# A change to a kernel

A Trainium2 kernel in Tile. Each change is traced through the code before it is run; then its result is given, and at the end why.

## The inputs

From the reference program:

~~~python
D_MODEL = 1024
BATCH = 1
SEQ = 256
DEPTH = 2
CHUNK = 64
N_BRANCH = 3
POOL_GROUPS = 4
POOL_GW = 128
POOL_W = POOL_GROUPS * POOL_GW
POOL_WINDOWS = (2, 4, 8, 16)
ML_HEADS = 4
ML_DH = 128
ML_W = ML_HEADS * ML_DH
CONV_W = 4
FOX_HEADS = 8
FOX_DH = 64
FOX_W = FOX_HEADS * FOX_DH
Q_BLOCK = 128
D_FF = 2816
N_EXPERTS = 8
TOP_K = 2
D_FF_EXPERT = 3584
MOE_BLOCK = 128
NORM_EPS = 1e-6
IN_SIZES = (POOL_W, ML_W, ML_W, ML_W, ML_W, ML_HEADS, ML_HEADS, FOX_W, FOX_W, FOX_W, FOX_HEADS, N_BRANCH * D_MODEL)
IN_W = sum(IN_SIZES)
N_DENSE = (DEPTH + 1) // 2
N_MOE = DEPTH // 2
DEPTH_2 = 1
HEAD_DIM = 64
RWKV_HEADS = 6
RWKV_W = RWKV_HEADS * HEAD_DIM
D_DECAY_LORA = 64
D_AAA_LORA = 64
D_GATE_LORA = 128
RWKV_SPLITS = (RWKV_W, RWKV_W, RWKV_W, D_DECAY_LORA, D_AAA_LORA, D_GATE_LORA)
RWKV_COLS = sum(RWKV_SPLITS)
GN_EPS = 64e-5
NSA_Q_HEADS = 6
NSA_KV_GROUPS = 2
NSA_Q_PER_KV = NSA_Q_HEADS // NSA_KV_GROUPS
NSA_W = NSA_Q_HEADS * HEAD_DIM
NSA_N_BRANCH = 3
CMP_LEN = 32
def setup_inputs(seed=0):
    out = dict(first_inputs(seed))
    for name, value in second_inputs(seed + 1).items():
        if name != "x":
            out[name + "_2"] = value
    return out
def setup_inputs(seed=0):
    import zlib
    import numpy as np
    out = dict(_drawn_inputs(seed))
    spreads = {}
    factors = {'ml_b_i': 64.0,
     'post_mix_norm_2': 3.577,
     'pre_ffn_norm_2': 3.566,
     'post_ffn_norm_2': 18.462,
     'rw_k_k_2': 27.071,
     'rw_k_a_2': 4.239,
     'rw_gn_w_2': 4.492,
     'rw_gn_b_2': 5.612,
     'cmp_pe_k_2': 64.0,
     'cmp_pe_v_2': 8.0,
     's5_lam_re_2': 64.0,
     's5_lam_im_2': 26.096,
     's5_log_dt_2': 27.136,
     's5_b_re_2': 37.088,
     's5_b_im_2': 36.808,
     's5_c_re_2': 35.6,
     's5_c_im_2': 36.2,
     'conv_b_2': 3.63,
     'ple_norm_2': 35.787}
    for name, (base, spread) in spreads.items():
        noise = np.random.default_rng([zlib.crc32(name.encode()), seed]).standard_normal(out[name].shape)
        drawn = base * np.exp(spread * noise) if base else spread * noise
        out[name] = __import__('jax').numpy.asarray(drawn.astype(out[name].dtype))
    for name, factor in factors.items():
        out[name] = (out[name] * factor).astype(out[name].dtype)
    return out
~~~

## The kernel

This version passes the check below. Parts that the changes do not touch are left out, as marked.

~~~python
import math
from contextlib import ExitStack, contextmanager
import numpy as np
import concourse.bass as bass
import concourse.tile as tile
from concourse import mybir
from concourse._compat import with_exitstack
F32 = mybir.dt.float32
F32R = mybir.dt.float32r
I32 = mybir.dt.int32
U32 = mybir.dt.uint32
U8 = mybir.dt.uint8
# ... lines 13 to 15 left out
P = 128
T = 256
D = 1024
EPS = 1e-6
BIG = 1e30
NT1 = 10
NRAW, NHL, NW = 3, 2, 6
MIX_UNITS = (1, 2, 3, 4, 5, 6, 0, 7, 8, 9, 10)
# ... lines 24 to 26 left out
        self.at = {}
        self.parts = []
        self.n = 0
    def add(self, name, a):
        a = np.asarray(a, np.float32)
        a = a.reshape(a.shape[0], -1)
        if a.shape[0] < P:
            a = np.concatenate([a, np.zeros((P - a.shape[0], a.shape[1]), np.float32)], 0)
        self.at[name] = (self.n, a.shape[1])
        self.parts.append(a)
        self.n += a.shape[1]
    def array(self):
        return np.ascontiguousarray(np.concatenate(self.parts, 1))
def cols_of(v):
    return np.asarray(v).reshape(-1, P).T
# ... lines 42 to 50 left out
class Seen:
    def __init__(self, ctx, tc, aps, at):
        self.ctx, self.tc, self.nc, self.aps = ctx, tc, tc.nc, aps
        self.at = at
        self.sets = {}
        self.early = []
        self.n = 0
        nc = self.nc
        e = ctx.enter_context
# ... lines 60 to 66 stand in the diff
        self.constants("c0", self.cst)
        self.ident = self.col("ident")
        self.mhalf = self.cst.tile([P, 16], F32, name="mhalf")
        nc.gpsimd.memset(self.mhalf, -0.5)
    @contextmanager
# ... lines 72 to 86 stand in the diff
        (queue or self.nc.scalar).dma_start(t, a)
        self.sets[name] = t
    def name(self, s):
        self.n += 1
        return f"{s}_{self.n}"
    def col(self, name, rows=slice(0, P)):
        rows = slice(0, rows) if isinstance(rows, int) else rows
        where, o, n = self.at[name]
        return self.sets[where][rows, o : o + n]
    def psA(self, shape):
        return self.ps.tile(shape, F32, tag="A", bufs=self.banks["A"], name=self.name("A"))
    def psB(self, shape):
        return self.ps.tile(shape, F32, tag="B", bufs=self.banks["B"], name=self.name("B"))
    def psN(self, shape):
        return self.ps.tile(shape, F32, tag="N", bufs=self.banks["N"], name=self.name("N"))
    def ahead(self, aps):
        for ap in aps:
            raw = self.slot("raw", 2048, F32)
            self.nc.sync.dma_start(raw, ap)
            self.early.append(raw)
    def unit(self, ap, n=2048, own=False):
        nc = self.nc
        place = self.own_slot if own else self.slot
        if self.early and not own:
            raw = self.early.pop(0)
        else:
            raw = place("raw", n, F32)
# ... lines 114 to 121 stand in the diff
    def own_slot(self, tag, n, dt):
        return self.act.tile([P, n], dt, tag=tag + "+", bufs=self.more[tag], name=self.name(tag))
    def slot(self, tag, n, dt):
        base, more = self.depth[tag][0], self.more.get(tag, 0)
        i = self.depth[tag][1]
        self.depth[tag][1] = (i + 1) % (base + more)
        pool, t, b = (self.ring, tag, base) if i < base else (self.act, tag + "+", more)
        return pool.tile([P, n], dt, tag=t, bufs=b, name=self.name(tag))
# ... lines 130 to 147 left out
        for k, tb in order:
# ... lines 149 to 157 left out
    def rstd(self, ss, n, count, eps):
        nc = self.nc
        r = self.act.tile([P, n], F32, tag=f"rstd{n}", bufs=4, name=self.name("rstd"))
        nc.gpsimd.tensor_scalar(r, ss, 1.0 / count, eps, op0=ALU.mult, op1=ALU.add)
        nc.gpsimd.tensor_tensor(r, r, self.mhalf[:, 0:n], op=ALU.pow)
        return r
    def sumsq(self, out, x, junk):
        nc = self.nc
        nc.vector.scalar_tensor_tensor(junk, x, 1.0, x, op0=ALU.mult, op1=ALU.mult, accum_out=out)
    def meansq(self, out, src):
        j = self.act.tile([P, 512], F32, tag=self.junk[0], bufs=self.junk[1], name=self.name("sqj"))
        for i in range(0, src.shape[-1], 512):
            n = i // 512
            self.nc.scalar.activation(j, src[:, i : i + 512], AF.Square, scale=D**-0.5, accum_out=out[:, n : n + 1])
    def halves(self, tag="msq"):
        t = self.cst.tile([P, 2, 2], F32, tag=tag, bufs=2, name=self.name(tag))
        return t
    def rms(self, m):
        r = self.cst.tile([P, 1], F32, tag="rms", bufs=8, name=self.name("rms"))
        self.nc.vector.tensor_scalar(r, m[:, 0:1], EPS, m[:, 1:2], op0=ALU.add, op1=ALU.add)
        self.nc.gpsimd.tensor_tensor(r, r, self.mhalf[:, 0:1], op=ALU.pow)
        return r
# ... lines 180 to 183 left out
    def make_T(self, src, nk, gain=None, tag="xT", bufs=1):
        hl = self.act.tile([P, 2, nk, T], F32R, tag=tag, bufs=bufs, name=self.name(tag))
        self.fill_T(hl, src, range(nk), gain)
        return hl[:, 0], hl[:, 1]
    def fill_T(self, hl, src, ks, gain=None):
        nc = self.nc
        hi, lo = hl[:, 0], hl[:, 1]
        for k0 in ks[::2]:
            ps = self.psB([P, 2, T])
# ... lines 193 to 195 left out
            if gain is None or isinstance(gain, float):
                g = 1.0 if gain is None else gain
                h, q, l = hi[:, k0 : k0 + 2], ps, lo[:, k0 : k0 + 2]
                nc.scalar.activation(h, q, AF.Copy, scale=g)
                nc.vector.scalar_tensor_tensor(l, q, g, h.bitcast(F32), op0=ALU.mult, op1=ALU.subtract)
            else:
                for k in (k0, k0 + 1):
                    h, q, l = hi[:, k], ps[:, k - k0], lo[:, k]
# ... lines 204 to 217 stand in the diff
        ws = A[f"ws{l}"]
        xs = A[f"xs{l}"]
        br = A[f"br{l}"]
        wo = A[f"wo{l}"]
        def tile_(shape, tag, dt=F32, bufs=1):
            return act.tile(shape, dt, tag=tag, bufs=bufs, name=self.name(tag))
# ... lines 224 to 226 left out
        hT = self.norm_T(x, self.col(f"mix_g{l}"), msq)
# ... lines 228 to 230 left out
        nc.vector.tensor_tensor(wgl, wgs, wgh.bitcast(F32), op=ALU.subtract)
        gp = self.psB([36, T])
        for k in range(8):
            self.mm3(gp, wgh[:, k], wgl[:, k], hT[0][:, k], hT[1][:, k], k == 0, k == 7)
# ... lines 235 to 262 left out
        for tb in range(2):
# ... lines 264 to 275 left out
        for tb in range(2):
            nc.vector.tensor_copy(fv[tb], o[tb])
        selc = tile_([12, 12, P], "selc", F32R)
        for h0, n, v in ((0, 4, 1.0), (4, 8, -8.0)):
            rows = self.ident[0:12, h0 : h0 + n].unsqueeze(2).to_broadcast([12, n, P])
# ... lines 281 to 301 left out
        def rows(i, step, put):
            outs = [self.psA([P, 512]) for _ in range(2)]
            for kh in range(2):
                self.xs_unit(self.unit(xs[i + kh]), hT, 4 * kh, outs, kh == 0, kh == 1)
                if step is not None:
                    next(step, None)
            for tb in range(2):
                put(tb, outs[tb])
        def put_pool(tb, o):
            nc.scalar.copy(pu[tb], o)
        def put_v(tb, o):
            nc.gpsimd.memset(mv[tb][:, :, P : P + 4], 1.0)
            nc.scalar.copy(mv[tb][:, :, 0:P], o.rearrange("p (h d) -> p h d", h=4))
# ... lines 315 to 318 left out
        def gate(i, nb, step=None):
            def put(tb, o):
                g = tile_([P, 512], "gt", bufs=8)
# ... lines 322 to 328 stand in the diff
            if step is not None:
                next(step, None)
            c = slice(nb * 512, nb * 512 + 512)
            for tb in range(2):
                g = gates[i, nb, tb]
                if (nb, tb) not in done[0]:
                    done[0].add((nb, tb))
                    nc.vector.scalar_tensor_tensor(mg[tb][:, c], g, 1.0, o[tb], op0=ALU.add, op1=ALU.mult)
                else:
                    nc.vector.scalar_tensor_tensor(g, g, 1.0, o[tb], op0=ALU.add, op1=ALU.mult)
                    e = nc.vector if last else nc.gpsimd
                    e.tensor_tensor(mg[tb][:, c], mg[tb][:, c], g, op=ALU.add)
# ... lines 341 to 343 left out
        rows(4, fox_steps, put_pool)
# ... lines 345 to 349 left out
        for _ in fox_steps:
# ... lines 351 to 357 left out
        for _ in ml_steps:
# ... lines 359 to 366 left out
        for _ in pool_steps:
# ... lines 368 to 371 left out
        mT = tile_([P, 2, 8, T], "xT", F32R)
# ... lines 373 to 376 left out
        msq = self.halves()
# ... lines 378 to 382 left out
    def fox(self, fqk, fv, Fh, selc, out, tile_):
# ... lines 384 to 403 left out
        def values(h, ps, fsum):
# ... lines 405 to 409 left out
            pT = tile_([P, 3, P], "pT", bufs=2)
# ... lines 411 to 417 left out
        prev = None
        for h in range(8):
# ... lines 420 to 422 left out
            prev = now
# ... lines 424 to 426 left out
    def mlstm(self, mqk, mv, mo, Mh, selc, acol, em, tile_):
# ... lines 428 to 447 left out
        def values(h, pt):
# ... lines 449 to 458 left out
            ss = tile_([P, 2], "m_ss", bufs=2)
# ... lines 460 to 468 left out
        prev = None
        for h in range(4):
# ... lines 471 to 473 left out
            prev = now
# ... lines 475 to 477 left out
    def pooled(self, pu, wgrp, scale, y, tile_):
# ... lines 479 to 493 left out
        prev = None
        for g in range(4):
# ... lines 496 to 498 left out
            prev = now
# ... lines 500 to 502 left out
    def ffn(self, x, msq, beside=iter(())):
        nc = self.nc
        gu, dn = self.aps["ffgu"], self.aps["ffdn"]
        hT = self.norm_T(x, self.col("ffn_g0"), msq)
# ... lines 507 to 527 left out
        msq = self.halves()
        for tb in range(2):
# ... lines 530 to 532 left out
    def split(self, a):
# ... lines 534 to 536 left out
        nc.scalar.copy(ah, a)
        nc.vector.tensor_tensor(al, a, ah.bitcast(F32), op=ALU.subtract)
        return ah, al
    def down(self, ab, w, acc, start, stop):
# ... lines 541 to 544 left out
        for k, tb in order:
            s = slice(tb * P, tb * P + P)
            for cb in range(2):
                c = slice(cb * 512, cb * 512 + 512)
                self.mm3(acc[tb][cb], ah[:, k, s], al[:, k, s], wh[:, k, c], wl[:, k, c], start and k == 0, stop and k == 1)
    def moe(self, x, msq, coming=()):
        nc, act = self.nc, self.act
        gain = self.col("ffn_g1")
        def tile_(shape, tag, dt=F32, bufs=1):
            return act.tile(shape, dt, tag=tag, bufs=bufs, name=self.name(tag))
# ... lines 555 to 561 stand in the diff
        hT = self.make_T(xn, 8, gain)
        xnh = tile_([P, 2, D], "xnh", F32R)
        xnl = tile_([P, 2, D], "xnl", F32R)
        for tb in range(2):
            nc.scalar.copy(xnh[:, tb], xn[tb])
            nc.vector.tensor_tensor(xnl[:, tb], xn[tb], xnh[:, tb].bitcast(F32), op=ALU.subtract)
# ... lines 568 to 570 left out
        nc.vector.tensor_tensor(wrs[:, :, 1], wr, wrs[:, :, 0].bitcast(F32), op=ALU.subtract)
# ... lines 572 to 575 left out
        lp = self.psB([16, T])
        for k in range(8):
            nc.tensor.matmul(lp, wrs[:, k].rearrange("p a e -> p (a e)"), hT[0][:, k], start=k == 0, stop=False)
            nc.tensor.matmul(lp, wrz[:, k].rearrange("p a e -> p (a e)"), hT[1][:, k], start=False, stop=k == 7)
        lT = tile_([16, T], "r_lT")
        nc.scalar.copy(lT, lp)
        ps = self.psB([P, 2, 2, 8])
        for tb in range(2):
# ... lines 584 to 590 left out
        for tb in range(2):
# ... lines 592 to 599 left out
        A = tile_(E2, "rA")
        nc.vector.tensor_tensor(A, o1, o2, op=ALU.add)
        before, ones = self.col("before"), self.col("ones")
        pos = tile_(E2, "pos")
        ps = self.psB(E2)
# ... lines 605 to 607 left out
        nc.vector.scalar_tensor_tensor(pos, ps, 1.0, A, op0=ALU.add, op1=ALU.mult)
# ... lines 609 to 619 left out
        ps = self.psB([P, 8])
        for tb in range(2):
            nc.tensor.matmul(ps, ones[:, 0:P], A[:, tb], start=tb == 0, stop=tb == 1)
        cm = tile_([P, 1], "cm")
        nc.vector.tensor_reduce(cm, ps, axis=AX.X, op=ALU.max)
        cmi = tile_([P, 1], "cmi", I32)
        nc.vector.tensor_copy(cmi, cm)
        iota = self.col("iota")
        W = self.aps["moe"]
        def choose(pcol, first):
            S = tile_([P, 2, P], "S", F32R, bufs=2)
            for tb in range(2):
                nc.vector.tensor_scalar(S[:, tb], iota[:, first : first + P], pcol[tb], None, op0=ALU.is_equal)
            ps = self.psB([P, 2, P])
            for tb in range(2):
                nc.tensor.transpose(ps[:, tb], S[:, tb].bitcast(F32), self.ident)
            ST = tile_([P, 2, P], "ST", F32R, bufs=2)
# ... lines 637 to 643 stand in the diff
                    nc.tensor.matmul(ps, S[:, tb], v[:, tb, c], start=i == 0, stop=i == 3)
                nc.scalar.copy(xr[:, c], ps)
            return xr
        def turn(src, tag, n, gain=None):
            xT = tile_([P, 2, n, P], tag, F32R, bufs=2)
            for k0 in range(0, n, 4):
                ps = self.psB([P, 4, P])
                for k in range(4):
                    nc.tensor.transpose(ps[:, k], src[:, (k0 + k) * P : (k0 + k) * P + P], self.ident)
                if gain is None:
                    q = slice(k0, k0 + 4)
                    nc.scalar.copy(xT[:, 0, q], ps)
                    nc.vector.tensor_tensor(xT[:, 1, q], ps, xT[:, 0, q].bitcast(F32), op=ALU.subtract)
                else:
                    for k in range(4):
                        q, g = k0 + k, gain[:, k0 + k : k0 + k + 1]
                        nc.scalar.activation(xT[:, 0, q], ps[:, k], AF.Copy, scale=g)
                        nc.vector.scalar_tensor_tensor(xT[:, 1, q], ps[:, k], g, xT[:, 0, q].bitcast(F32), op0=ALU.mult, op1=ALU.subtract)
            return xT
        def up(xg, unit, m):
            o = self.psA([P, 512])
            for kh in range(2):
# ... lines 666 to 668 left out
                for k in range(4):
                    q = 4 * kh + k
                    self.mm3(o, xg[:, 0, q], xg[:, 1, q], wh[:, k], wl[:, k], q == 0, q == 7)
# ... lines 672 to 677 left out
        def down(aT, unit, acc, start, stop):
            for kh in range(2):
# ... lines 680 to 682 left out
                for k in range(2):
                    q = 2 * kh + k
# ... lines 685 to 691 stand in the diff
                nc.vector.tensor_tensor(ol[:, c], acc[cb], oh[:, c].bitcast(F32), op=ALU.subtract)
            return oh, ol
        def give(oh, ol, ST, gcol):
            for tb in range(2):
                for c in halves():
                    ps = self.psB([P, 512])
                    nc.tensor.matmul(ps, ST[:, tb], oh[:, c], start=True, stop=False)
# ... lines 699 to 706 left out
        S, ST = chosen(0)
        STs, xg = {0: ST}, {0: turn(gather(S), "xg", 8, gain)}
# ... lines 709 to 711 left out
        for i, (e, c) in enumerate(steps):
            if e + 1 < 8:
                if c == 1:
                    S, STs[e + 1] = chosen(e + 1)
                elif c == 2:
                    xr = gather(S)
                elif c == 3:
                    xg[e + 1] = turn(xr, "xg", 8, gain)
            more = i + 1 < len(steps)
            if more:
                ne, nch = steps[i + 1]
                u = unit_of(ne, nch)
                g = up(xg[ne], u, 0)
# ... lines 725 to 728 left out
            if more:
                a = gated(g, up(xg[ne], u, 1))
            if c == 0:
                acc = [self.psB([P, 512]) for _ in range(2)]
            down(aT, unit_of(e, c), acc, c == 0, c == NCH - 1)
            if c == NCH - 1:
# ... lines 735 to 741 stand in the diff
                pe = tile_([P, 2], "pe")
                ge = tile_([P, 2], "ge")
                nc.vector.tensor_copy(pe, pos[:, :, bass.ds(e, 1)])
                nc.vector.tensor_copy(ge, G[:, :, bass.ds(e, 1)])
                S, ST = choose([pe[:, tb : tb + 1] for tb in range(2)], P)
                xe = turn(gather(S), "xg", 8, gain)
                acc = [self.psB([P, 512]) for _ in range(2)]
                for c in range(NCH):
                    unit = lambda j, c=c: self.unit(W[bass.ds(e * (6 * NCH) + (6 * c + j), 1)].rearrange("u p n -> p (u n)"), own=True)
                    a = gated(up(xe, unit, 0), up(xe, unit, 1))
# ... lines 752 to 773 stand in the diff
        kT = tile_([P, 2, T], "kT")
        uT = tile_([P, 2, T], "uT")
        nc.gpsimd.memset(kc[:, :, 2], 0.0)
        nc.gpsimd.tensor_copy(kc[:, 0, 2, 0:32:2], col("pe_k"))
        nc.gpsimd.tensor_copy(kc[:, 1, 2, 0:32:2], col("pe_v"))
        def project(u):
            ps = self.psA([P, 2, T])
            self.ws_unit(self.unit(ws[u]), hT, ps)
            for fb in range(2):
                b = 2 * u + fb - 2
                z = ps[:, fb]
                if b < 0:
                    nc.scalar.copy(uT[:, b + 2], z)
                elif b < 11:
                    nc.scalar.activation(zs[:, b], z, AF.Copy, scale=omu[:, b : b + 1])
                    nc.vector.scalar_tensor_tensor(zs[:, b, 1:T], z[:, 0 : T - 1], mu[:, b : b + 1], zs[:, b, 1:T], op0=ALU.mult, op1=ALU.add)
                elif b < 14:
                    nc.scalar.copy(qT[:, b - 11], z)
# ... lines 792 to 804 left out
        ps = [self.psA([P, 288]) for _ in range(2)]
        for kh in range(2):
# ... lines 807 to 809 left out
            for k in range(4):
                q = 4 * kh + k
                for tb in range(2):
                    s = slice(tb * P, tb * P + P)
                    self.mm3(ps[tb], hT[0][:, q, s], hT[1][:, q, s], wh[:, k], wl[:, k], q == 0, q == 7)
        for tb in range(2):
            nc.scalar.copy(vw[tb][:, 0:T], ps[tb][:, 0:T])
            nc.scalar.activation(vw[tb][:, T : T + 18], ps[tb][:, T : T + 18], AF.Tanh, scale=0.5)
            nc.vector.tensor_scalar(vw[tb][:, T : T + 18], vw[tb][:, T : T + 18], 0.5, 0.5, op0=ALU.mult, op1=ALU.add)
        s5 = self.s5(uT, tile_, o_all)
        nsa = self.nsa(qT, kc, kT, vw, tile_, o_all)
# ... lines 821 to 824 left out
        for g in (s5, nsa):
            for _ in g:
                pass
        if dump is not None:
# ... lines 829 to 834 stand in the diff
        for kh in (1, 0):
            self.fill_T(mT, o_all, range(4 * kh, 4 * kh + 4))
            for nb in range(2):
                self.xs_unit(self.unit(wo[2 * nb + kh]), (mT[:, 0], mT[:, 1]), 4 * kh, outs[nb], kh == 1, kh == 0)
        return self.add_normed(x, [[outs[cb][tb] for cb in range(2)] for tb in range(2)], "post_mix_g", "kc")
# ... lines 840 to 846 stand in the diff
                self.meansq(ms[:, tb, cb : cb + 1], ps[tb][cb])
        for tb in range(2):
            r = self.rms(ms[:, tb])
            for cb in range(2):
                c = slice(cb * 512, cb * 512 + 512)
                nc.vector.scalar_tensor_tensor(f[tb][:, c], ps[tb][cb], r, g[:, c], op0=ALU.mult, op1=ALU.mult)
                e = nc.vector if cb else nc.gpsimd
                e.tensor_tensor(x[tb][:, c], x[tb][:, c], f[tb][:, c], op=ALU.add)
                self.meansq(msq[:, tb, cb : cb + 1], x[tb][:, c])
        return msq
    def rwkv(self, zs, tile_, o_all):
        nc, col = self.nc, self.col
        N3 = [P, 3, T]
        R, K = zs[:, 0:3], zs[:, 3:6]
        def psR(shape):
            return self.ps.tile(shape, F32, tag="B", bufs=self.banks["B"], name=self.name("B"))
        half = tile_([P, 6], "half")
        nc.vector.tensor_scalar(half, col("w0a0"), 0.5, None, op0=ALU.mult)
        wg = tile_([P, 2 * 384], "lora")
# ... lines 866 to 869 left out
        sq = tile_(N3, "tmpA")
# ... lines 871 to 873 left out
        for tb in range(2):
# ... lines 875 to 881 left out
        ld = tile_(N3, "ld")
# ... lines 883 to 890 left out
        nc.vector.tensor_scalar(ld, ld, 1.0, c0, op0=ALU.add, op1=ALU.mult)
# ... lines 892 to 894 left out
        ps = psR([6, T])
        for tb in range(2):
# ... lines 897 to 904 left out
        for tb in range(2):
# ... lines 906 to 936 left out
        for tb in range(2):
# ... lines 938 to 941 left out
        ep = tile_([P, 6, P], "tmpA")
# ... lines 943 to 973 left out
            Am = tile_([P, 6, 4, P], ("xT", "big")[c])
# ... lines 975 to 1090 left out
    def nsa(self, qT, kc, kT, vw, tile_, o_all):
        nc, col = self.nc, self.col
        w1 = self.aps["cmp_w1"]
        w2 = tile_([P, 192], "cw2")
# ... lines 1095 to 1126 left out
        for tb in range(2):
# ... lines 1128 to 1148 left out
            pT = self.psN([96, 2, P])
            for g in range(2):
                nc.tensor.transpose(pT[:, g], pc[:, 3 * g : 3 * g + 3].rearrange("p h n -> p (h n)"), self.ident)
            pTs = tile_([96, 2, P], "pT", bufs=2)
# ... lines 1153 to 1161 left out
        for tb in range(2):
# ... lines 1163 to 1181 left out
        def values(br, h, ps, fsum):
# ... lines 1183 to 1187 left out
            pT = tile_([P, 3, P], "pT", bufs=2)
# ... lines 1189 to 1203 left out
        prev = None
        for br in range(2):
            for h in range(6):
# ... lines 1207 to 1209 left out
                prev = now
# ... lines 1211 to 1233 left out
    def s5_tables(self):
        def tile_(shape, tag, dt=F32, bufs=1):
            return self.act.tile(shape, dt, tag=tag, bufs=bufs, name=self.name(tag))
# ... lines 1237 to 1243 left out
        col = self.col
# ... lines 1245 to 1251 left out
        mag = self.exp_exact(t0, tile_)
        v.tensor_tensor(th, lim, dt, op=ALU.mult)
        v.tensor_scalar(t0, th, 1.0 / (2 * math.pi), MAGIC, op0=ALU.mult, op1=ALU.add)
        v.tensor_scalar(t0, t0, MAGIC, None, op0=ALU.subtract)
# ... lines 1256 to 1261 left out
        psh, psl = tile_(S8, "s_ph", F32R), tile_(S8, "s_pl")
        v.tensor_copy(psh, psi)
        v.tensor_tensor(psl, psi, psh.bitcast(F32), op=ALU.subtract)
# ... lines 1265 to 1271 stand in the diff
        pos = col("pos").unsqueeze(1).to_broadcast([P, 4, T])
        for h in range(2):
            k = slice(4 * h, 4 * h + 4)
# ... lines 1275 to 1277 left out
            def wrap():
                v.tensor_scalar(qh, fh, MAGIC, None, op0=ALU.add)
                v.tensor_scalar(qh, qh, MAGIC, None, op0=ALU.subtract)
                v.tensor_tensor(fh, fh, qh, op=ALU.subtract)
# ... lines 1282 to 1297 left out
        v.tensor_tensor(cs, cs, mag, op=ALU.mult)
        v.tensor_tensor(sn, sn, mag, op=ALU.mult)
# ... lines 1300 to 1311 left out
        v.tensor_tensor(t1, t1, t2, op=ALU.subtract)
        v.tensor_tensor(fi, t1, t0, op=ALU.mult)
        C8 = [P, 8, 32]
# ... lines 1315 to 1352 stand in the diff
            rot = tile_([P, 2, T], "s_rot", bufs=2)
            nc.sync.dma_start(rot.rearrange("p a t -> p (a t)"), self.parked[:, 2 * T * k : 2 * T * (k + 1)])
            sn, cs = rot[:, 0], rot[:, 1]
# ... lines 1356 to 1358 left out
            w1, w2, g = w_(), w_(), w_()
            csb = cs.unsqueeze(1).to_broadcast([P, 2, T])
            snb = sn.unsqueeze(1).to_broadcast([P, 2, T])
            v.tensor_tensor(w1, ps, csb, op=ALU.mult)
            v.tensor_tensor(w2, ps, snb, op=ALU.mult)
            nc.gpsimd.tensor_tensor(w1[:, 0], w1[:, 0], w2[:, 1], op=ALU.add)
            nc.gpsimd.tensor_tensor(w2[:, 0], w1[:, 1], w2[:, 0], op=ALU.subtract)
            mg = mag[:, k : k + 1].to_broadcast([P, T])
            v.tensor_tensor_scan(g[:, 0], mg, w1[:, 0], 0.0, op0=ALU.mult, op1=ALU.add)
# ... lines 1368 to 1376 stand in the diff
        y, t = w_(), w_()
        for j in range(2):
            v.scalar_tensor_tensor(y[:, j], uT[:, j], col("d_s5")[:, j : j + 1], py[:, j], op0=ALU.mult, op1=ALU.add)
# ... lines 1380 to 1383 left out
        v.scalar_tensor_tensor(yl, y, 0.5, yh.bitcast(F32), op0=ALU.mult, op1=ALU.subtract)
        wh, wl = self.unit(self.aps["glu_2"], 1024)
        wh = wh.rearrange("p (k f) -> p k f", k=2)
        wl = wl.rearrange("p (k f) -> p k f", k=2)
        for tb in range(2):
# ... lines 1389 to 1396 left out
    def conv_ffn(self, x, msq):
        nc, act = self.nc, self.act
        col = self.col
        gu, dn = self.aps["upgu_2"], self.aps["dn_2"]
        hT = self.norm_T(x, col("pre_ffn_g"), msq)
# ... lines 1402 to 1413 left out
        def part(u):
            o = self.psA([P, 2, T])
            self.ws_unit(self.unit(gu[u]), hT, o)
# ... lines 1417 to 1424 left out
        for u in range(nu):
            last = u == nu - 1
            g = None if last else part(2 * u + 2)
            ab = self.split(a)
            if not last:
# ... lines 1430 to 1488 stand in the diff
            self.meansq(msq[:, tb], x[tb])
        return msq
    def run(self, out):
        x = self.load_x(self.aps["x"])
        with self.phase("tm0"):
            msq = self.token_mixing(0, x, self.first_msq(x))
        with self.phase("ffn", None, 3, 1):
            msq = self.ffn(x, msq, self.s5_tables())
# ... lines 1497 to 1509 stand in the diff
            t = self.cst.tile([P, D], F32, name=f"x{tb}")
            self.nc.sync.dma_start(t, ap[tb * P : tb * P + P])
            x.append(t)
        return x
def pack(I):
    I = {k: np.asarray(v) for k, v in I.items()}
    C0, CL, CM, C2, C3, C5, R = (Cols() for _ in range(7))
    A = {}
    C0.add("ident", np.eye(P))
    tt = np.arange(P)
    tri = np.where(tt[None, :] <= tt[:, None], 0.0, -BIG)
    CL.add("maskt", np.concatenate([np.zeros((P, P)), tri], 1))
    triT = np.where(tt[None, :] >= tt[:, None], 0.0, BIG)
    CL.add("maskT", np.concatenate([triT, np.zeros((P, P))], 1))
    C0.add("ones", np.ones((P, T)))
# ... lines 1525 to 1571 left out
    at = {}
# ... lines 1573 to 1576 left out
def pack2(I, A, C0, C2, C3, C5, R):
    C0.add("pre_mix_g", cols_of(I["pre_mix_norm_2"][0]))
    C0.add("pre_ffn_g", cols_of(I["pre_ffn_norm_2"][0]))
    for n, k in (("final_g", "final_norm_g"), ("post_mix_g", "post_mix_norm_2"), ("post_ffn_g", "post_ffn_norm_2"),
                 ("ple_g", "ple_norm_2")):
        R.add(n, I[k].reshape(1, -1))
    R.add("gn", np.concatenate([I["rw_gn_w_2"], I["rw_gn_b_2"]], 1))
    w = I["w_in_2"][0]
    sizes = (("r", 384), ("k", 384), ("v", 384), ("la", 128), ("gl", 128), ("q", 384), ("kc", 128), ("vc", 128), ("ks", 128),
# ... lines 1586 to 1590 left out
    qh = S["q"].reshape(D, 2, 3, 64).transpose(0, 2, 1, 3).reshape(D, 384)
    dup = lambda a: np.concatenate([a[:, 0:64], a[:, 0:64], a[:, 64:], a[:, 64:]], 1)
    cols = [S["s5"], S["r"], S["k"], S["v"], S["la"], S["gl"], qh, dup(S["kc"]), dup(S["vc"]), S["ks"], S["kw"]]
    A["ws_2"] = units_ws(np.concatenate(cols, 1))
# ... lines 1595 to 1604 stand in the diff
        for h in range(2):
            hind[64 * h : 64 * h + 64, b, 2 * b + h] = 1.0
    C2.add("hind", hind)
    C2.add("hindT", hind.transpose(2, 1, 0))
    i = np.arange(P)
    up, upi = i[None] > i[:, None], i[None] >= i[:, None]
    C2.add("mask4", np.concatenate([up, upi], 1))
    C2.add("maskl", up.T)
    lev = []
    for l in range(7):
        m = 1 << l
        lev.append((i[:, None] // (2 * m) == i[None] // (2 * m)) & (i[:, None] // m % 2 == 0) & (i[None] // m % 2 == 1))
    A["lev_2"] = np.stack(lev, 1).astype(np.float32).reshape(P, -1)
    pe = lambda a: a.reshape(16, P).T
    C2.add("pe_k", pe(I["cmp_pe_k_2"][0]))
    C2.add("pe_v", pe(I["cmp_pe_v_2"][0]))
    w1 = lambda a: a.reshape(16, P, P).transpose(1, 0, 2).reshape(P, 2048)
    A["cmp_w1"] = np.stack([w1(I["cmp_w1_k_2"][0]), w1(I["cmp_w1_v_2"][0])])
# ... lines 1623 to 1629 left out
    cm = -slopes[None, :, None] * np.abs(dc)[:, None] + np.where(dc >= 0, 0.0, -BIG)[:, None]
# ... lines 1631 to 1647 left out
    for m, n in enumerate(("re", "im")):
        bm = I["s5_b_" + n + "_2"][0].reshape(2, 4, 2, 64, 16)
        cm = I["s5_c_" + n + "_2"][0].reshape(8, 2, 16, 64)
# ... lines 1651 to 1669 left out
def kernel(**inputs):
# ... lines 1671 to 1673 left out
    A, at = pack(inputs)
    arrays, aps = {}, {}
    for name, a in A.items():
        arrays[f"in_{name}"] = a
        aps[name] = nc.dram_tensor(f"in_{name}", a.shape, mybir.dt.from_np(a.dtype), kind="ExternalInput").ap()
# ... lines 1679 to 1683 left out
~~~

## The check

Each version is built for the chip and then run in the instruction-level simulator with its race detector on. The run must end, and the outputs must be finite and agree with the reference within bounds. A version can fail by a data race, a semaphore race, a deadlock, NaN or inf, wrong values, a read of memory that it has not written, or a refusal by the build. The simulator fills memory that was never written with NaN and refuses most reads of bytes that still belong to an earlier tile. Tile gives a tile its slot at its first write; tiles of one tag take their slots in the order in which the code first writes them, while other ready work may be reordered; a deadlock over slots is found when the kernel is built.

## Change 1, to the kernel above

~~~diff
--- before.py
+++ after.py
@@ -60,7 +60,8 @@
         self.ring = e(tc.tile_pool(name="ring", bufs=1))
         self.cst = e(tc.tile_pool(name="cst", bufs=1))
         dram = e(tc.tile_pool(name="dram", bufs=1, space=bass.MemoryType.DRAM))
-        self.parked = dram.tile([P, 2 * 8 * T + 3 * 8 * 32 + 8], F32, name="parked")
+        self.parked_e = dram.tile([2, P, D], F32, name="parked_e")
+        self.parked = dram.tile([P, 2 * 8 * T + 2 * 8 * 32 + 8], F32, name="parked")
         self.act = None
         self.depth = {"raw": [NRAW, 0], "hi": [NHL, 0], "lo": [NHL, 0]}
         self.more = {}
@@ -72,15 +73,17 @@
     def phase(self, name, consts=None, raw=0, parts=0, banks={"A": 4, "B": 4}, junk=("sqj", 2)):
         psum = self.tc.tile_pool(name=name + "_ps", bufs=1, space=bass.MemoryType.PSUM)
         with self.tc.tile_pool(name=name, bufs=1) as p, psum as self.ps:
-            self.act, self.banks, self.junk = p, banks, junk
+            self.act, self.banks, self.junk, self.count = p, banks, junk, 0
             self.more = {"raw": raw, "hi": parts, "lo": parts}
             for tag, d in self.depth.items():
-                d[1] = len(self.early) % (d[0] + self.more[tag]) if tag == "raw" else 0
+                d[1] = 0
             if consts:
                 self.constants(consts, p)
             yield
         self.act = None
         self.sets.pop(consts, None)
+    def rowbuf(self, tb, dt=F32):
+        return self.cst.tile([P, D], dt, tag=f"xn{tb}", name=self.name("xn"))
     def constants(self, name, pool, queue=None):
         a = self.aps[name]
         t = pool.tile([P, a.shape[1]], F32, name=self.name(name))
@@ -114,8 +117,10 @@
             nc.sync.dma_start(raw, ap)
         hi = place("hi", n, F32R)
         lo = place("lo", n, F32R)
-        for i in range(0, n, 1024):
-            c = slice(i, min(i + 1024, n))
+        step = 512 if self.count < 3 else 1024
+        self.count += 1
+        for i in range(0, n, step):
+            c = slice(i, min(i + step, n))
             nc.scalar.copy(hi[:, c], raw[:, c])
             nc.vector.tensor_tensor(lo[:, c], raw[:, c], hi[:, c].bitcast(F32), op=ALU.subtract)
         return hi, lo
@@ -204,14 +209,36 @@
                     nc.scalar.activation(h, q, AF.Copy, scale=gain[:, k : k + 1])
                     nc.vector.scalar_tensor_tensor(l, q, gain[:, k : k + 1], h.bitcast(F32), op0=ALU.mult, op1=ALU.subtract)
     def norm_T(self, x, gain, msq):
+        return self.scaled_T(x, [self.rms(msq[:, tb]) for tb in range(2)], gain)
+    def scaled_T(self, x, r, gain):
         nc = self.nc
-        xn = [self.act.tile([P, D], F32, tag=f"xn{tb}", name=self.name("xn")) for tb in range(2)]
-        r = [self.rms(msq[:, tb]) for tb in range(2)]
+        xn = [self.rowbuf(tb) for tb in range(2)]
         for cb in range(2):
             c = slice(cb * 512, cb * 512 + 512)
             nc.vector.tensor_scalar(xn[0][:, c], x[0][:, c], r[0], None, op0=ALU.mult)
             nc.scalar.activation(xn[1][:, c], x[1][:, c], AF.Copy, scale=r[1])
         return self.make_T(xn, 8, gain)
+    def two_norms(self, x, g):
+        nc = self.nc
+        xg = [self.rowbuf(tb) for tb in range(2)]
+        ms, mg = self.halves("msf"), self.halves()
+        for tb in range(2):
+            for cb in range(2):
+                c = slice(cb * 512, cb * 512 + 512)
+                nc.vector.tensor_tensor(xg[tb][:, c], x[tb][:, c], g[:, c], op=ALU.mult)
+                self.meansq(mg[:, tb, cb : cb + 1], xg[tb][:, c])
+                self.meansq(ms[:, tb, cb : cb + 1], x[tb][:, c])
+        r1, r12 = [], []
+        for tb in range(2):
+            v, w = (self.cst.tile([P, 1], F32, tag="rms", bufs=8, name=self.name("rms")) for _ in range(2))
+            nc.vector.tensor_scalar(v, ms[:, tb, 0:1], EPS, ms[:, tb, 1:2], op0=ALU.add, op1=ALU.add)
+            nc.vector.tensor_scalar(w, v, EPS, mg[:, tb, 0:1], op0=ALU.mult, op1=ALU.add)
+            nc.vector.tensor_tensor(w, w, mg[:, tb, 1:2], op=ALU.add)
+            nc.gpsimd.tensor_tensor(w, w, self.mhalf[:, 0:1], op=ALU.pow)
+            nc.gpsimd.tensor_tensor(v, v, self.mhalf[:, 0:1], op=ALU.pow)
+            r1.append(v)
+            r12.append(w)
+        return xg, r1, r12
     def token_mixing(self, l, x, msq):
         nc, act = self.nc, self.act
         A = self.aps
@@ -322,7 +349,7 @@
                 nc.scalar.activation(g, o, AF.Tanh, scale=0.5)
                 gates[i, nb, tb] = g
             rows(8 + 4 * i + 2 * nb, step, put)
-        mg = [tile_([P, D], f"xn{tb}") for tb in range(2)]
+        mg = [self.rowbuf(tb) for tb in range(2)]
         done = [set(), set()]
         def branch(i, nb, y, step=None, last=False):
             o = self.xs_block([br[2 * i + nb]], y)
@@ -555,7 +582,7 @@
         def halves():
             return [slice(cb * 512, cb * 512 + 512) for cb in range(2)]
         r = [self.rms(msq[:, tb]) for tb in range(2)]
-        xn = [tile_([P, D], f"xn{tb}") for tb in range(2)]
+        xn = [self.rowbuf(tb) for tb in range(2)]
         for c in halves():
             nc.vector.tensor_scalar(xn[0][:, c], x[0][:, c], r[0], None, op0=ALU.mult)
             nc.scalar.activation(xn[1][:, c], x[1][:, c], AF.Copy, scale=r[1])
@@ -637,7 +664,7 @@
             nc.scalar.copy(ST, ps)
             return S, ST
         def gather(S):
-            xr = tile_([P, D], "xn0")
+            xr = self.rowbuf(0)
             for c in halves():
                 ps = self.psB([P, 512])
                 for i, (tb, v) in enumerate(((0, xnh), (0, xnl), (1, xnh), (1, xnl))):
@@ -685,7 +712,7 @@
                     for cb, c in enumerate(halves()):
                         self.mm3(acc[cb], aT[:, 0, q], aT[:, 1, q], wh[:, k, c], wl[:, k, c], start and q == 0, stop and q == 3)
         def take(acc):
-            oh = tile_([P, D], "xn1", F32R)
+            oh = self.rowbuf(1, F32R)
             ol = tile_([P, D], "bgain", F32R)
             for cb, c in enumerate(halves()):
                 nc.scalar.copy(oh[:, c], acc[cb])
@@ -735,7 +762,8 @@
                 out = (*take(acc), STs[e], [G[:, tb, e : e + 1] for tb in range(2)])
         give(*out)
         self.ahead(coming)
-        final = self.bcast("final_g", D, "xT")
+        final = self.slot("raw", D, F32)
+        self.row_to(final, "final_g")
         over = nc.values_load(cmi[0:1, 0:1], min_val=0, max_val=T)
         with self.tc.If(over > P):
             with self.tc.For_i(0, 8, 1) as e:
@@ -752,22 +780,24 @@
                     down(turn(a, "aT", 4), unit, acc, c == 0, c == NCH - 1)
                 give(*take(acc), ST, [ge[:, tb : tb + 1] for tb in range(2)])
         return final
+    def row_to(self, t, name):
+        _, o, m = self.at[name]
+        self.nc.scalar.dma_start(t, self.aps["rows"][:, o : o + m].partition_broadcast(P))
     def bcast(self, name, n, tag=None):
         _, o, m = self.at[name]
         t = self.act.tile([P, n], F32, tag=tag or ("b_" + name), name=self.name("b_" + name))
         self.nc.scalar.dma_start(t, self.aps["rows"][:, o : o + n].partition_broadcast(P))
         return t
-    def second_mix(self, x, msq, dump=None):
+    def second_mix(self, x, hT, dump=None):
         nc, act = self.nc, self.act
         ws, xs = self.aps["ws_2"], self.aps["xs_2"]
         def tile_(shape, tag, dt=F32, bufs=1):
             return act.tile(shape, dt, tag=tag, bufs=bufs, name=self.name(tag))
         col = self.col
-        hT = self.norm_T(x, col("pre_mix_g"), msq)
-        o_all = [tile_([P, D], f"xn{tb}") for tb in range(2)]
+        o_all = [self.rowbuf(tb) for tb in range(2)]
         mu = col("mu")
         omu = tile_([P, 11], "omu")
-        nc.vector.tensor_scalar(omu, mu, -1.0, 1.0, op0=ALU.mult, op1=ALU.add)
+        nc.gpsimd.tensor_scalar(omu, mu, -1.0, 1.0, op0=ALU.mult, op1=ALU.add)
         zs = tile_([P, 11, T], "zs")
         qT = tile_([P, 3, T], "qT")
         kc = tile_([P, 2, 3, T], "kc")
@@ -829,6 +859,7 @@
             for tb in range(2):
                 nc.sync.dma_start(dump[tb * P : tb * P + P], o_all[tb])
             return
+        self.embed(tile_)
         mT = tile_([P, 2, 8, T], "xT", F32R)
         wo = self.aps["wo_2"]
         outs = [[bank([P, 512]) for _ in range(2)] for bank in (self.psA, self.psN)]
@@ -840,7 +871,7 @@
     def add_normed(self, x, ps, gain, tag="bgain"):
         nc = self.nc
         g = self.bcast(gain, D, tag)
-        f = [self.act.tile([P, D], F32, tag=f"xn{tb}", name=self.name("f")) for tb in range(2)]
+        f = [self.rowbuf(tb) for tb in range(2)]
         ms, msq = self.halves("msf"), self.halves()
         for tb in range(2):
             for cb in range(2):
@@ -1265,7 +1296,7 @@
         park = tile_([P, self.parked.shape[1]], "park")
         NT = 2 * 8 * T
         tab = park[:, 0:NT].rearrange("p (k a t) -> p k a t", k=8, a=2)
-        nc.gpsimd.tensor_copy(park[:, NT + 768 : NT + 776], mag)
+        nc.gpsimd.tensor_copy(park[:, NT + 512 : NT + 520], mag)
         f, q = tab[:, :, 1], tab[:, :, 0]
         yield
         hp = col("half_pi")
@@ -1315,38 +1346,34 @@
         cr = col("c_re").rearrange("p (k c) -> p k c", k=8)
         ci = col("c_im").rearrange("p (k c) -> p k c", k=8)
         frb, fib = fr.unsqueeze(2).to_broadcast(C8), fi.unsqueeze(2).to_broadcast(C8)
-        co = park[:, NT : NT + 768].rearrange("p (i k c) -> p i k c", i=3, k=8)
-        co = [co[:, i] for i in range(3)]
+        co = park[:, NT : NT + 512].rearrange("p (i k c) -> p i k c", i=2, k=8)
+        co = [co[:, i] for i in range(2)]
         yield
         v.tensor_tensor(co[0], cr, frb, op=ALU.mult)
         v.tensor_tensor(co[1], ci, fib, op=ALU.mult)
         v.tensor_tensor(co[0], co[0], co[1], op=ALU.subtract)
-        v.tensor_scalar(co[1], co[0], -1.0, None, op0=ALU.mult)
-        v.tensor_tensor(co[2], cr, fib, op=ALU.mult)
         w = tile_(C8, "s_w")
         v.tensor_tensor(w, ci, frb, op=ALU.mult)
-        v.scalar_tensor_tensor(co[2], co[2], -1.0, w, op0=ALU.mult, op1=ALU.subtract)
+        v.tensor_tensor(co[1], cr, fib, op=ALU.mult)
+        v.scalar_tensor_tensor(co[1], co[1], -1.0, w, op0=ALU.mult, op1=ALU.subtract)
         yield
         nc.gpsimd.dma_start(self.parked, park)
     def s5(self, uT, tile_, o_all):
         nc, col = self.nc, self.col
         v = nc.vector
         NT = 2 * 8 * T
-        cm = tile_([P, 776], "s_cm")
+        cm = tile_([P, 520], "s_cm")
         nc.sync.dma_start(cm, self.parked[:, NT:])
-        co = cm[:, 0:768].rearrange("p (i k c) -> p i k c", i=3, k=8)
-        co = [co[:, i] for i in range(3)]
-        mag = cm[:, 768:776]
+        co = cm[:, 0:512].rearrange("p (i k c) -> p i k c", i=2, k=8)
+        mag = cm[:, 512:520]
         def w_(dt=F32, shape=[P, 2, T]):
             return tile_(shape, "w", dt, NW)
         bb = col("b_s5").rearrange("p (m j s) -> p m j s", m=2, j=2)
         py = self.psN([P, 2, T])
-        def put(k, w1, w2):
+        def put(k, w1):
             o = py[32 * (k % 4) : 32 * (k % 4) + 32, k // 4]
-            nc.tensor.matmul(o, co[0][:, k], w1[:, 0], start=True, stop=False)
-            nc.tensor.matmul(o, co[1][:, k], w2[:, 1], start=False, stop=False)
-            nc.tensor.matmul(o, co[2][:, k], w2[:, 0], start=False, stop=False)
-            nc.tensor.matmul(o, co[2][:, k], w1[:, 1], start=False, stop=True)
+            nc.tensor.matmul(o, co[:, 0, k], w1[:, 0], start=True, stop=False)
+            nc.tensor.matmul(o, co[:, 1, k], w1[:, 1], start=False, stop=True)
         prev = None
         for k in range(8):
             j, r = k // 4, slice(32 * (k % 4), 32 * (k % 4) + 32)
@@ -1368,9 +1395,11 @@
             v.tensor_tensor_scan(g[:, 1], mg, w2[:, 0], 0.0, op0=ALU.mult, op1=ALU.add)
             v.tensor_tensor(w1, g, csb, op=ALU.mult)
             v.tensor_tensor(w2, g, snb, op=ALU.mult)
+            nc.gpsimd.tensor_tensor(w1[:, 0], w1[:, 0], w2[:, 1], op=ALU.subtract)
+            nc.gpsimd.tensor_tensor(w1[:, 1], w1[:, 1], w2[:, 0], op=ALU.add)
             if prev:
                 put(*prev)
-            prev = k, w1, w2
+            prev = k, w1
             yield
         put(*prev)
         yield
@@ -1430,59 +1459,52 @@
                 a = gated(u + 1, g, part(2 * u + 3))
             self.down(ab, self.unit(dn[u]), acc, u == 0, last)
         self.add_normed(x, acc, "post_ffn_g")
-    def embed(self):
-        nc, act = self.nc, self.act
-        pT = act.tile([P, 2, T], F32, tag="pT", name=self.name("pT"))
-        nc.scalar.dma_start(pT, self.aps["p_2"])
-        ph = act.tile([P, 2, T], F32R, tag="ph", name=self.name("ph"))
-        pl = act.tile([P, 2, T], F32R, tag="pl", name=self.name("pl"))
+    def embed(self, tile_):
+        nc = self.nc
+        pT = tile_([P, 2, T], "s_rot", bufs=2)
+        nc.sync.dma_start(pT, self.aps["p_2"])
+        ph, pl = tile_([P, 2, T], "ld", F32R), tile_([P, 2, T], "tmpA", F32R)
         nc.scalar.copy(ph, pT)
-        nc.vector.tensor_tensor(pl, pT, ph.bitcast(F32), op=ALU.subtract)
+        nc.gpsimd.tensor_tensor(pl, pT, ph.bitcast(F32), op=ALU.subtract)
         wh, wl = self.unit(self.aps["ple_2"][0])
         wh = wh.rearrange("p (k f) -> p k f", k=2)
         wl = wl.rearrange("p (k f) -> p k f", k=2)
-        e = [act.tile([P, D], F32, tag=f"e{tb}", name=self.name("e")) for tb in range(2)]
-        ss = act.tile([P, 2], F32, tag="nss", bufs=2, name=self.name("nss"))
-        j = act.tile([P, D], F32, tag="fj", name=self.name("fj"))
-        g = self.bcast("ple_g", D, "bgain")
+        ms = self.halves("mse")
         for tb in range(2):
             s = slice(tb * P, tb * P + P)
+            e = tile_([P, D], "kc")
             for cb in range(2):
                 c = slice(cb * 512, cb * 512 + 512)
-                ps = self.psA([P, 512])
+                ps = self.psB([P, 512])
                 for k in range(2):
                     self.mm3(ps, ph[:, k, s], pl[:, k, s], wh[:, k, c], wl[:, k, c], k == 0, k == 1)
-                nc.scalar.copy(e[tb][:, c], ps)
-            self.sumsq(ss[:, tb : tb + 1], e[tb], j)
-        r = self.rstd(ss, 2, D, EPS)
-        for tb in range(2):
-            nc.vector.scalar_tensor_tensor(e[tb], e[tb], r[:, tb : tb + 1], g, op0=ALU.mult, op1=ALU.mult)
-        return e
-    def finish(self, x, e, out):
+                nc.scalar.copy(e[:, c], ps)
+                self.meansq(ms[:, tb, cb : cb + 1], e[:, c])
+            nc.gpsimd.tensor_scalar(e, e, self.rms(ms[:, tb]), 1.0, op0=ALU.mult, op1=ALU.mult)
+            nc.gpsimd.dma_start(self.parked_e[tb], e)
+    def finish(self, x, out):
         nc, act = self.nc, self.act
+        e = []
+        g = self.bcast("ple_g", D, "ple_g")
+        for tb in range(2):
+            t = act.tile([P, D], F32, tag=f"e{tb}", name=self.name("e"))
+            nc.sync.dma_start(t, self.parked_e[tb])
+            nc.gpsimd.tensor_scalar(t, t, 0.5, 1.0, op0=ALU.mult, op1=ALU.mult)
+            nc.gpsimd.tensor_tensor(t, t, g, op=ALU.mult)
+            e.append(t)
         xT = self.make_T(x, 8)
         wg = self.aps["pleg_2"]
+        for tb in range(2):
+            nc.gpsimd.tensor_tensor(x[tb], x[tb], e[tb], op=ALU.add)
         for nb in range(2):
             o = self.xs_block([wg[2 * nb], wg[2 * nb + 1]], xT)
             c = slice(nb * 512, nb * 512 + 512)
             for tb in range(2):
                 t = act.tile([P, 512], F32, tag="ft", bufs=2, name=self.name("ft"))
                 nc.scalar.activation(t, o[tb], AF.Tanh, scale=0.5)
-                nc.vector.tensor_scalar(t, t, 0.5, 0.5, op0=ALU.mult, op1=ALU.add)
                 nc.vector.tensor_tensor(t, t, e[tb][:, c], op=ALU.mult)
                 nc.vector.tensor_tensor(t, t, x[tb][:, c], op=ALU.add)
                 nc.sync.dma_start(out[tb * P : tb * P + P, c], t)
-    def final_norm(self, x, g):
-        nc = self.nc
-        ms, msq = self.halves("msf"), self.halves()
-        for tb in range(2):
-            self.meansq(ms[:, tb], x[tb])
-            r = self.rms(ms[:, tb])
-            for cb in range(2):
-                c = slice(cb * 512, cb * 512 + 512)
-                nc.vector.scalar_tensor_tensor(x[tb][:, c], x[tb][:, c], r, g[:, c], op0=ALU.mult, op1=ALU.mult)
-                self.meansq(msq[:, tb, cb : cb + 1], x[tb][:, c])
-        return msq
     def first_msq(self, x):
         msq = self.halves()
         for tb in range(2):
@@ -1497,13 +1519,16 @@
         with self.phase("tm1"):
             msq = self.token_mixing(1, x, msq)
         with self.phase("moe", "cM", 5, 1):
-            msq = self.final_norm(x, self.moe(x, msq, [self.aps["ws_2"][u] for u in MIX_UNITS[0:NRAW]]))
+            g = self.moe(x, msq, [self.aps["ws_2"][u] for u in MIX_UNITS[0 : NRAW - 1]])
+            norms = self.two_norms(x, g)
         with self.phase("mix", "c2", banks=MIX_BANKS, junk=("w", NW)):
-            msq = self.second_mix(x, msq)
+            hT = self.scaled_T(norms[0], norms[2], self.col("pre_mix_g"))
+            for tb in range(2):
+                self.nc.vector.scalar_tensor_tensor(x[tb], x[tb], norms[1][tb], g, op0=ALU.mult, op1=ALU.mult)
+            msq = self.second_mix(x, hT)
         with self.phase("cffn", "c3", 3, 1):
-            e = self.embed()
             self.conv_ffn(x, msq)
-            self.finish(x, e, out)
+            self.finish(x, out)
     def load_x(self, ap):
         x = []
         for tb in range(2):
@@ -1595,10 +1620,10 @@
     vg = np.concatenate([S["vs"], S["vw"], S["g"], np.zeros((D, 14), np.float32)], 1)
     A["xs_2"] = vg.reshape(2, 4, P, 288).transpose(0, 2, 1, 3).reshape(2, P, -1)
     A["wo_2"] = units_xs(I["w_out_2"][0])
-    C2.add("mu", cols_of(I["shift_mu_2"][0]))
-    C2.add("w0a0", np.concatenate([cols_of(I["rw_w0_2"][0]), cols_of(I["rw_a0_2"][0])], 1))
+    C0.add("mu", cols_of(I["shift_mu_2"][0]))
+    C0.add("w0a0", np.concatenate([cols_of(I["rw_w0_2"][0]), cols_of(I["rw_a0_2"][0])], 1))
     for n, k in (("k_k", "rw_k_k_2"), ("k_a", "rw_k_a_2"), ("r_k", "rw_r_k_2")):
-        C2.add(n, cols_of(I[k][0]))
+        C0.add(n, cols_of(I[k][0]))
     A["lora"] = np.concatenate([np.concatenate([I["rw_w2_2"][0], I["rw_a2_2"][0]], 0), I["rw_g2_2"][0]], 1)
     hind = np.zeros((P, 3, 6))
     for b in range(3):
~~~

### Trace

1. Hunks in order.
- `__init__`: new DRAM tile `parked_e` [2,128,1024]; `parked` shrinks by 256 columns.
- `phase`: resets `count`, and sets `d[1] = 0` for all tags. New `rowbuf` makes tags `xn0`/`xn1` in the `cst` pool.
- `unit`: step 512 for the first three units of a phase.
- `norm_T` is split into `rms` plus `scaled_T`; `two_norms` is new, using `rowbuf`, `halves` and `rms` tiles.
- `mg`, `xn` of moe, `gather`, `take`, `o_all` and `f` move to `rowbuf`.
- moe: `final` becomes a `raw` slot filled by `row_to`.
- `second_mix` takes `hT`; `omu` goes to gpsimd; `embed(tile_)` is called inside mix.
- `s5_tables`/`s5`: two coefficient sets instead of three, magnitude at offset 512; two extra gpsimd ops; two matmuls in `put`.
- `embed` parks its rows in DRAM; `finish` reloads them. `final_norm` is removed.
- `run`: two units ahead, `two_norms` in moe, `scaled_T` and the x update in mix.
- pack2: `mu`, `w0a0`, `k_k`, `k_a`, `r_k` go from C2 to C0.

2. Parked layout. `NT` = 4096. Two sets of 8*32 = 256 give 512 columns, then 8 for `mag`: 4096+512+8 = 4616, which equals `2*8*T + 2*8*32 + 8`. `cm` is [128,520] and `self.parked[:, NT:]` is 520 wide. `mag` is written at `NT + 512 : NT + 520` and read at `cm[:, 512:520]`. The sizes agree.

3. The s5 algebra. The old sum is co0·w1[0] − co0·w2[1] + co2·(w2[0] + w1[1]). The new gpsimd ops make w1[0] −= w2[1] and w1[1] += w2[0], followed by co0·w1[0] + co1·w1[1], where the new co1 holds the old co2 formula, −cr·fi − ci·fr. Equal. All operands of those gpsimd ops are SBUF `w` tiles, so the Trainium skill's PSUM page, which bars GpSimd from PSUM, is respected. `put(*prev)` now takes two values and `prev = k, w1` supplies two.

4. Do the tiles fetched ahead survive the closing of the moe pool? NCH is 3584/512 = 7; 8 experts times 7 chunks times 6 units is 336, and 336 mod (3+5) = 0. On this count the two early units take indices 0 and 1 and `final` takes 2, all below base 3, hence in `ring`. The old version put three units at those indices. `own=True` units use `own_slot` and do not move the index. In mix, `more` is 0, so every raw is in the ring; the third unit waits for the release of `final`, whose last reader is the x update issued before `second_mix`. That closes.

5. The two norms. With v = ms + EPS, r1 = v^-0.5; the second norm of x·r1·g needs r1·(mg/v + EPS)^-0.5 = (mg + EPS·v)^-0.5, which is what `w` computes. `w` reads `v` before the in-place pow of `v`, and Tile orders that write after the read. The four `rms` tiles fit the 8 buffers. The values are right.

6. Slots of `xn0`. The `cst` pool is `tc.tile_pool(name="cst", bufs=1)`, and `rowbuf` gives `tag=f"xn{tb}"` with no `bufs`, so each tag has one slot. The earlier `xn` tiles died with their phase pool; these live across phases. For each user, is the previous tile of the tag finished before the next first write?
- `token_mixing`: `xn` is read by `make_T`, later `mg` is written, from `g` and `o`. No read of the old tile follows the new one. Closed.
- `add_normed`: `f` is written from `ps`, r and `g`. In second_mix the psum comes from `fill_T(mT, o_all, ...)`, complete before `f`. Closed.
- moe: `gather` takes xn0 and reads `xnh`/`xnl`; `take` writes `oh` in xn1. The previous `oh` is consumed by `give(*out)` on the expert schedule, as in the old single slot. The last `oh` is finished by the last `give`.

7. The chain across moe and mix. `two_norms` does `xg = [self.rowbuf(tb) for tb in range(2)]` and writes `xg[tb][:, c]` from x and g. Tile X0 takes the one slot of `xn0`, X1 that of `xn1`. It returns `xg`, so `norms[0]` is [X0, X1]. In mix, `self.scaled_T(norms[0], norms[2], ...)` calls `xn = [self.rowbuf(tb) for tb in range(2)]`, naming Y0 and Y1 under the same tags. Is there a second slot, or an alias that lets Y0 be X0? No: the shape, tag and pool are the same, and a new tile object is requested.

8. First trip, cb = 0: `nc.vector.tensor_scalar(xn[0][:, c], x[0][:, c], r[0], None, op0=ALU.mult)`. Its output is Y0[:, 0:512], Y0's first write, so it needs the slot of `xn0`. Its input is X0[:, 0:512]. X0 is released only after all its accessors, and this instruction is one of them. The instruction therefore waits for a release that waits for the instruction. The last trip, cb = 1, also reads X0[:, 512:1024], so even the first half alone would not free X0. The activation from X1 into Y1 has the same loop on `xn1`. Reordering other ready work cannot help, because the cycle is within one instruction and its own operand's release.

9. Could the old callers share this? `norm_T(x, ...)` passes the model's x, held in separate tags `x0`/`x1`, so only the mix call has source and destination in one tag. The cycle is confined to that call and is unconditional there.

10. Remaining places. `embed` uses `kc` at [128,1024], smaller than kc's 2*3*256 = 1536 elements; its gpsimd inputs `pT`, `ph` and `e` are SBUF. `parked_e` is written by gpsimd DMA and read through the same DRAM tile, so Tile tracks it. `finish`: e' = 0.5·e·g, x + e' + tanh·e' equals the sigmoid form; x is altered after `make_T` reads it. The moved constants enter C0 beside `pre_mix_g`, which the same function already adds there. No other fault appears in these lines.

11. Weighing. The arithmetic, layouts and ring slots close. The certain fault is `scaled_T(norms[0], ...)`, which writes single-slot tags `xn0`/`xn1` while reading the tiles that hold those slots. It is met at scheduling, before any simulated value. The forecast is a slot deadlock found by the build.

Verdict before the run: it deadlocks (chance of passing: 4 in 100).

### Result

The version deadlocked.

~~~text
DeadlockException: Deadlock detected!
Tile xn_2612_15658 (needed by I-15660, InstTensorScalarPtr from kernel.py::218) is waiting for a slot of tag 'xn0' of pool 'cst' (bufs=1); all of that tag's slots are held by xn_2595_15610.
Tile xn_2613_15659 (needed by I-15661, InstActivation from kernel.py::219) is waiting for a slot of tag 'xn1' of pool 'cst' (bufs=1); all of that tag's slots are held by xn_2596_15611.
Tile hi_2635_15844 (needed by I-15846, InstTensorCopy from kernel.py::124) is waiting for a slot of tag 'hi' of pool 'ring' (bufs=2); all of that tag's slots are held by hi_2628_15716, hi_2631_15779.
Tile b_gn_2687_16215 (needed by I-16216, InstDMACopy from kernel.py::789) is waiting for a slot of tag 'lora' of pool 'mix' (bufs=1); all of that tag's slots are held by lora_2650_16090.
Tile raw_2646_16029 (needed by I-16030, InstDMACopy from kernel.py::117) is waiting for a slot of tag 'raw' of pool 'ring' (bufs=3); all of that tag's slots are held by raw_2634_15842, raw_2638_15907, raw_2642_15968.
Tile s_rot_2759_16761 (needed by I-16762, InstDMACopy from kernel.py::1381) is waiting for a slot of tag 's_rot' of pool 'mix' (bufs=2); all of that tag's slots are held by s_rot_2739_16649, s_rot_2748_16711.
If the tiles on a line above must be live at the same time, raise bufs= for their tag or give some of them another tag.
  line 1705, in kernel: with tile.TileContext(nc) as tc:
~~~

## Trying a fix

Steps 7 and 8 found it: `xn_2612` and `xn_2613`, from `scaled_T`, wait for slots held by `xn_2595` and `xn_2596`, the `xg` tiles it reads. Scaling `xg` in place removes the second request and keeps `rowbuf` at one slot.

~~~diff
--- before.py
+++ after.py
@@ -211,7 +211,7 @@
     def norm_T(self, x, gain, msq):
         return self.scaled_T(x, [self.rms(msq[:, tb]) for tb in range(2)], gain)
-    def scaled_T(self, x, r, gain):
+    def scaled_T(self, x, r, gain, xn=None):
         nc = self.nc
-        xn = [self.rowbuf(tb) for tb in range(2)]
+        xn = xn or [self.rowbuf(tb) for tb in range(2)]
         for cb in range(2):
             c = slice(cb * 512, cb * 512 + 512)
@@ -1523,5 +1523,5 @@
             norms = self.two_norms(x, g)
         with self.phase("mix", "c2", banks=MIX_BANKS, junk=("w", NW)):
-            hT = self.scaled_T(norms[0], norms[2], self.col("pre_mix_g"))
+            hT = self.scaled_T(norms[0], norms[2], self.col("pre_mix_g"), norms[0])
             for tb in range(2):
                 self.nc.vector.scalar_tensor_tensor(x[tb], x[tb], norms[1][tb], g, op0=ALU.mult, op1=ALU.mult)
~~~

Each half is read and rewritten at the same addresses, after the squares in `two_norms` have read it, and `make_T` then reads the scaled rows. No new tile is requested, so both circular waits vanish; `norm_T` still takes fresh buffers. No space is added. The other waits in the message likely follow from the missing `hT`. A space refusal or another fault in the large change, hidden by the stop at scheduling, remains possible. Chance of passing: 86 in 100.

The patched version passed the check.

The run confirms that the mix phase can be ordered and that the values hold, though the patched version was not run on a chip. The patch cures the fault for the check and keeps the shared row buffers and both norms. It gives up the unscaled `xg`, which no printed line reads later. Giving `xg` a tag of its own would also remove the circular waits, at the price of space; that was not run, and whether the space is there is not shown.

## Why change 1 failed

The rule: a tag's slot passes to a new tile only when every access to the old tile is done. `rowbuf` passes no `bufs` and `cst` is opened with `bufs=1`, so `xn0` and `xn1` have one slot each.

Before the change `final_norm` scaled `x` in place, and `norm_T` read `x` and wrote the separate `xn` tags, so source and destination never shared a slot.

On a chip. The build stops while the instructions are being ordered, so no program exists and nothing reaches a chip.

The trace in hindsight. Steps 7 and 8 decided it, and step 9 rightly confined it to the mix call.

Step 4 is false in "the third unit waits for the release of `final`". All `ring` tiles of tag `raw` share three slots, and any freed one serves; an early unit's tile frees once it is split. The message shows the three slots held by later units.

Step 4 also inferred that `NCH` is 3584/512 = 7, since the line that defines `NCH` is left out. The eight experts and the six units per chunk are in printed lines (`e + 1 < 8`, `e * (6 * NCH) + (6 * c + j)`), and 336 mod 8 = 0 is right arithmetic on that inference.

The patched version keeps the `parked` layout, the s5 coefficients, the parking in `embed` and the moved constants, so those closures hold in the simulator.

To carry over. When row buffers move from per-phase pools to one pool with `bufs=1`, check every call whose input may itself be such a buffer. A helper that requests a new tile of a single-slot tag, and whose first write to it reads the tile that holds the slot, can never get the slot.
